# A change to a kernel

A Trainium2 kernel in raw Bass for eight cores. Each change is traced through the code before it is run; then its result is given, and at the end why.

## The inputs

From the reference program:

~~~python
D_MODEL = 1024
BATCH = 1
SEQ = 16384
DEPTH = 1
DEC_BATCH = 128
DEC_SEQ = 1
PAST_LEN = 16384
D_MIX = D_MODEL
D_ATTN = D_MIX // 2
D_POOL = D_MIX - D_ATTN
HEAD_DIM = 64
N_HEADS = D_ATTN // HEAD_DIM
N_KV_HEADS = 2
GROUP = N_HEADS // N_KV_HEADS
D_KV = N_KV_HEADS * HEAD_DIM
WINDOW = 128
BLOCK = 128
POOL_WINDOWS = (2, 4, 8, 16)
N_POOL_GROUPS = len(POOL_WINDOWS)
POOL_GROUP_DIM = D_POOL // N_POOL_GROUPS
POOL_STATE = max(POOL_WINDOWS) - 1
D_IN_PROJ = D_ATTN + 2 * D_KV + D_ATTN + D_POOL + D_POOL
EPS = 1e-6
NEG_INF = -1e30
def setup_inputs(seed: int = 0) -> dict:
    key = jax.random.key(seed)
    ks = jax.random.split(key, 16)
    f32 = jnp.float32
    return {
        "x_prompt": jax.random.normal(ks[0], (BATCH, SEQ, D_MODEL), f32),
        "x_sample": jax.random.normal(ks[1], (DEC_BATCH, DEC_SEQ, D_MODEL), f32),
        "cache_k": jax.random.normal(ks[2], (DEPTH, DEC_BATCH, WINDOW, N_KV_HEADS, HEAD_DIM), f32),
        "cache_v": jax.random.normal(ks[3], (DEPTH, DEC_BATCH, WINDOW, N_KV_HEADS, HEAD_DIM), f32),
        "state_pool": jax.random.normal(ks[4], (DEPTH, DEC_BATCH, POOL_STATE, D_POOL), f32),
        "norm_w": 1.0 + 0.02 * jax.random.normal(ks[5], (DEPTH, D_MODEL), f32),
        "w_in": jax.random.normal(ks[6], (DEPTH, D_MODEL, D_IN_PROJ), f32) * D_MODEL ** -0.5,
        "q_norm_w": 1.0 + 0.02 * jax.random.normal(ks[7], (DEPTH, HEAD_DIM), f32),
        "k_norm_w": 1.0 + 0.02 * jax.random.normal(ks[8], (DEPTH, HEAD_DIM), f32),
        "sinks": 0.5 * jax.random.normal(ks[9], (DEPTH, N_HEADS), f32),
        "w_pool": jax.random.normal(ks[10], (DEPTH, N_POOL_GROUPS, POOL_GROUP_DIM, POOL_GROUP_DIM), f32) * POOL_GROUP_DIM ** -0.5,
        "pool_scale": 1.0 + 0.02 * jax.random.normal(ks[11], (DEPTH, D_POOL), f32),
        "w_out": jax.random.normal(ks[12], (DEPTH, D_MIX, D_MODEL), f32) * D_MIX ** -0.5,
    }
~~~

## The kernel

This version passes the check below. Parts that the changes do not touch are left out, as marked.

~~~python
import numpy as np
from contextlib import ExitStack
import concourse.bass as bass
import concourse.mybir as mybir
from concourse.bass_utils import run_bass_kernel_spmd
F32 = mybir.dt.float32
BF16 = mybir.dt.bfloat16
AF = mybir.ActivationFunctionType
ALU = mybir.AluOpType
AX = mybir.AxisListType
NCORE = 8
DM = 1024
SEQ = 16384
TOK = SEQ // NCORE
TT = 512
NTILE = TOK // TT
NSMP = 128 // NCORE
NCOL = 2304
EPS = 1e-6
POOLW = (2, 4, 8, 16)
C_QW, C_KW, C_PS, C_SK, C_RC, C_DM, NCF, F_ID = 0, 1, 2, 6, 10, 74, 138, 458
NCST1, NCST = NCF + 64, 586
C_ID, C_MP, C_MC, C_MF, C_BLK = 0, 128, 256, 384, 512
K, V, U0, Q0, GA0, GP0 = 0, 1, 2, 6, 10, 14
HALO, SMP = "h", "s"
WIDTH = {HALO: 128, SMP: NSMP, 0: TT, 1: TT, 2: TT, 3: TT}
NORMW = {**WIDTH, SMP: 5 * NSMP}
XBLK = ([(0, b * 128, 128) for b in range(4)] + [(HALO, 0, 128)] + [(1, b * 128, 128) for b in range(4)]
        + [(SMP, 0, NSMP)] + [(t, b * 128, 128) for t in range(2, NTILE) for b in range(4)])
XLAST = {0: 3, HALO: 4, 1: 8, SMP: 9, 2: 13, 3: 17}
XFIRST = {0: 0, 1: 5, 2: 10, 3: 14}
XHALO, XSMP = 4, 9
XBUF = [n for n in range(18) if n not in (XHALO, XSMP)]
NX = len(XBLK)
NBANK = 4
NXB = 4
DENSE = [0, 1, 2, 3]
LAST = NTILE - 1
_CACHE = {}
SMPJ = [K] + list(range(Q0, Q0 + 4)) + list(range(U0, U0 + 4)) + list(range(GA0, GA0 + 8))
SMPV = 18 * NSMP
GATES = list(range(GP0, GP0 + 4)) + list(range(GA0, GA0 + 4))
ENGINES = ("PE", "ACT", "DVE", "POOL", "SP")
TOOK = {"group": 1.43, "nrm": 0.25, "pp": 0.42, "xt": 0.07, "sc": 0.31, "pv": 0.49, "small": 0.5}
LAG = {"z": 0.21, "nrm": 0.69, "ln": 0.02, "nq": 2.08, "pp": 2.83, "pp_out": 0.02, "out": 0.44, "xh": 1.71,
       "xt": 3.28, "xe": 0.1, "sc": 0.47, "mk": 1.43, "ea": 0.02, "el": 1.07, "eb": 2.4, "mix": 2.12}
BLOCKS = {0: (0.27, 4.18, 1.13, 4.54), 1: (0.02, 8.3, 2.69, 6.86), 2: (0.85, 6.62, 3.5, 6.99),
          3: (-0.2, 5.14, 2.66, 4.6)}
ROWS = {0: (0.01, 1.54), HALO: (6.52, -0.44), 1: (44.0, 1.52), SMP: (2.19, 0.42), 2: (3.39, 3.23), 3: (5.46, 9.03)}
WORDER = [0, 3, 4, 5, 6, 2, 1, 8, 7]
LANDED = [2.7, 11.7, 22.5, 26.0, 32.3, 38.9, 40.5, 41.4, 45.4]
X1GATE = [6, 7, 9, 9]
MISC = {"att0": 37.0, "pool0": 45.0, "snk": 14.27, "kt": 12.42, "hist": 17.02, "snu": 24.79, "spl": 29.7,
        "spp": 30.05, "ssc": 24.33, "sgs": 0.42}
START = [(0, K), (0, V), (0, Q0), (0, Q0 + 1), (HALO, K), (HALO, V), (0, Q0 + 2), (0, Q0 + 3), (0, GA0), (0, GA0 + 3),
         (0, GA0 + 1), (0, GA0 + 2), (0, U0), (HALO, U0), (0, U0 + 1), (0, U0 + 2), (0, U0 + 3), (1, V), (1, K),
         (0, GP0 + 1), (0, GP0), (0, GP0 + 2), (0, GP0 + 3), (1, Q0), (1, U0), (1, Q0 + 1), (1, U0 + 1), (1, Q0 + 2),
         (1, U0 + 2), (1, Q0 + 3), (1, U0 + 3), (SMP, K)]
BESIDE = {1: [V, K, None, Q0, None, Q0 + 1, None, U0, None, Q0 + 2, None, U0 + 2, U0 + 3, U0 + 1, None, None, Q0 + 3,
              None],
          2: [K, None, None, None, Q0, U0 + 1, V, Q0 + 1, None, None, U0 + 2, U0, Q0 + 2, None, Q0 + 3, U0 + 3, None,
              None],
          3: [None] * 16}
def is_qk(j):
    return j == K or Q0 <= j < GA0
class Line:
    def __init__(self):
        self.marks = {engine: [] for engine in ENGINES}
        self.now = 0.0
        self.due = []
        self.pool_free = 0.0
        self.banks = [[None, 0.0] for _ in range(NBANK)]
        self.bank_of, self.before = {}, {}
        self.norms = 0
    def on(self, engine, time, *step):
        self.marks[engine].append((time, step))
    def pe(self, took, *step):
        self.on("PE", self.now, *step)
        self.now += took
    def later(self, time, make, *args):
        self.due.append((time, make, args))
        self.due.sort(key=lambda d: d[0])
    def fill(self):
        while self.due and self.due[0][0] <= self.now:
            _, make, args = self.due.pop(0)
            make(self, *args)
    def pass_time(self, until=None):
        nxt = [self.due[0][0]] if self.due else []
        self.now = max(self.now, min(nxt + ([until] if until is not None else [])))
        self.fill()
    def rows_due(self, src):
        return any(make == row_transpose and XBLK[args[0]][0] == src for _, make, args in self.due)
    def arrive(self, time):
        while self.now < time:
            self.pass_time(time)
    def flush(self):
        while self.due:
            self.pass_time()
    def take_bank(self, *label):
        while True:
            free = [b for b in self.banks if b[1] is not None]
            bank = min(free, key=lambda b: b[1]) if free else None
            if bank and bank[1] <= self.now:
                break
            self.pass_time(bank[1] if bank else None)
        self.bank_of[label], self.before[label] = self.banks.index(bank), bank[0]
        bank[0], bank[1] = label, None
    def read_out(self, time, *label):
        self.banks[self.bank_of[label]][1] = time
    def steps(self, engine):
        return [step for _, step in sorted(self.marks[engine], key=lambda m: m[0])]
def norm_matmul(line, src, j):
    line.take_bank("nrm", src, j)
    line.pe(TOOK["nrm"] if src in DENSE else 0.1, "nrm", src, j)
    t = line.now
    line.on("ACT", t + LAG["ln"], "nrm", src, j)
    line.read_out(t + 1.0, "nrm", src, j)
    line.on("DVE", t + LAG["nq"], "nq", src, j)
    line.read_out(t + LAG["nq"] + 0.9, "z", src, j)
    line.norms -= 1
def pool_proj(line, src, g):
    line.take_bank("pp", src, g)
    line.pe(TOOK["pp"] if src in DENSE else 0.1, "pp", src, g)
    line.on("DVE", line.now + LAG["pp_out"], "pp", src, g)
    line.read_out(line.now + LAG["pp_out"] + 0.85, "pp", src, g)
def project(line, src, j):
    half = TOOK["group"] / 2 if src in DENSE else 2.0 if src == SMP else 0.25
    while is_qk(j) and line.norms == 2 or line.rows_due(src):
        line.pass_time()
    line.take_bank("z", src, j)
    line.pe(half, "z1", src, j)
    if src in DENSE:
# ... lines 133 to 139 left out
    else:
        line.read_out(end + LAG["z"] + 0.7, "z", src, j)
    if U0 <= j < Q0 and src in DENSE:
        g = j - U0
        start = max(end + 1.0, line.pool_free)
        line.on("POOL", start, "ps", src, g)
# ... lines 146 to 150 left out
def output(line, src, b, nh):
    line.take_bank("out", src, b, nh)
    line.pe(TOOK["group"] / 2, "out1", src, b, nh)
    line.fill()
    line.pe(TOOK["group"] / 2, "out", src, b, nh)
    line.on("DVE", line.now + LAG["out"], "out", src, b, nh)
    line.read_out(line.now + LAG["out"] + 0.9, "out", src, b, nh)
    if nh == 1:
        line.on("SP", line.now + 1.2, "out", src, b, nh)
    line.fill()
def row_transpose(line, n):
    line.take_bank("xt", n)
    line.pe(TOOK["xt"], "xt", n)
    line.on("DVE", line.now + LAG["xe"], "xe", n)
    line.read_out(line.now + LAG["xe"] + 0.85, "xt", n)
def rows_in(line, n, time):
    line.on("ACT", time, "xs", n)
    line.on("DVE", time + LAG["xh"], "xh", n)
    line.on("SP", time + LAG["xh"] + 1.5, "xh", n)
    line.later(time + LAG["xt"], row_transpose, n)
def scores(line, t, s):
    line.pe(TOOK["sc"], "sc", t, s)
    line.on("ACT", line.now + LAG["sc"], "sc", t, s)
    line.on("DVE", line.now + LAG["mk"], "mk", t, s)
def weighted(line, t, b):
    line.pe(TOOK["pv"], "pv", t, 2 * b)
    line.pe(TOOK["pv"], "pv", t, 2 * b + 1)
    end = line.now
    line.on("DVE", end + LAG["ea"], "ea", t, b)
    line.on("ACT", end + LAG["el"], "el", t, b)
    line.on("DVE", end + LAG["eb"], "eb", t, b)
    line.on("POOL", end + LAG["mix"], "eb", t, b)
def attention_block(line, t, b, base):
    first, every, second, lag = BLOCKS[t]
    time = base + first + every * b
    line.later(time, scores, t, 2 * b)
    line.later(time + second, scores, t, 2 * b + 1)
    line.later(time + lag, weighted, t, b)
def startup(line):
    for n in range(4):
        rows_in(line, n, ROWS[0][0] + ROWS[0][1] * n)
    rows_in(line, XHALO, ROWS[HALO][0])
    for b in range(4):
        attention_block(line, 0, b, MISC["att0"])
    line.pool_free = MISC["pool0"]
    for src, j in START:
        for gi in (1, 2) if (src, j) == (HALO, U0) else () if src == SMP else (j // 2,):
            line.arrive(LANDED[WORDER.index(gi)])
        project(line, src, j)
        if (src, j) == (HALO, U0):
            for i in range(4):
                rows_in(line, XFIRST[1] + i, ROWS[1][0] + ROWS[1][1] * i)
        if (src, j) == (0, GP0 + 3):
            base = line.now
            line.on("SP", base + 1.0, "xr0")
            line.on("SP", base + 12.0, "sld")
            line.on("POOL", max(base + 0.2, line.pool_free), "uh", 1)
            rows_in(line, XSMP, base + ROWS[SMP][0])
            for i in range(4):
                rows_in(line, XFIRST[2] + i, base + ROWS[2][0] + ROWS[2][1] * i)
    line.flush()
def gates(line, t):
    if t == 1:
        line.on("ACT", line.now + MISC["sgs"], "sgs")
    for j in GATES:
        project(line, t, j)
        if t == 2 and j == GP0 + 1:
            sample_merge(line)
        if t == 2 and GA0 <= j < GA0 + 2:
            output(line, SMP, 0, j - GA0)
def attention(line, t):
    nxt, prv, base = t + 1, t - 1, line.now
# ... lines 223 to 227 left out
    for b in range(4):
        attention_block(line, t, b, base)
        if t + 2 < NTILE:
            rows_in(line, XFIRST[t + 2] + b, base + ROWS[3][0] + ROWS[3][1] * b)
    if t == 1:
        sample_in(line, base)
# ... lines 234 to 239 left out
def small(line, kind, *rest):
    line.take_bank(kind, *rest)
    line.pe(TOOK["small"], kind, *rest)
    line.on("DVE", line.now + 0.25, kind, *rest)
    line.on("SP", line.now + 1.2, kind, *rest)
    line.read_out(line.now + 1.1, kind, *rest)
def sample_scores(line, hh):
    line.take_bank("ssc", hh)
    line.pe(0.5, "ssc", hh)
    line.on("ACT", line.now + 0.25, "ssc", hh)
    line.read_out(line.now + 0.9, "ssc", hh)
    line.on("DVE", line.now + 1.0, "ssc", hh)
def sample_merge(line):
    line.take_bank("sden")
    line.take_bank("sx")
    line.pe(2.4, "spv")
    line.on("DVE", line.now + 0.25, "sepi")
    line.read_out(line.now + 1.5, "sden")
    line.read_out(line.now + 1.5, "sx")
def sample_in(line, base):
    line.later(base + MISC["snk"], small, "snk")
    line.later(base + MISC["snu"], small, "snu")
    for a in range(2):
        line.later(base + MISC["kt"] + 3 * a, small, "kt", a)
        line.later(base + MISC["hist"] + 3 * a, small, "hist", a)
    for g in range(4):
        line.on("DVE", base + MISC["spl"] + 0.2 * g, "spl", g)
        line.later(base + MISC["spp"] + g, pool_proj, SMP, g)
    line.later(base + MISC["ssc"], sample_scores, 0)
    line.later(base + MISC["ssc"] + 1, sample_scores, 1)
def make_order():
    line = Line()
    startup(line)
    for t in range(1, NTILE):
        if t == LAST:
            line.on("SP", line.now + 1, "fin_kv")
            line.later(line.now + 5, small, "fin_u")
        gates(line, t)
        attention(line, t)
    return line
# ... lines 280 to 311 left out
class Queue:
    def __init__(self, handle):
        self.h = handle
        self.seen = {}
    def wait_ge(self, sem, value):
        if self.seen.get(id(sem), 0) < value:
            self.seen[id(sem)] = value
            self.h.wait_ge(sem, value)
def build_program():
    nc = bass.Bass("TRN2", target_bir_lowering=False)
    def din(name, shape):
        return nc.dram_tensor(name, list(shape), F32, kind="ExternalInput").ap()
    def dout(name, shape):
        return nc.dram_tensor(name, list(shape), F32, kind="ExternalOutput").ap()
# ... lines 326 to 328 left out
    cv = din("cv", [NSMP, 128, 128])
    sp_in = din("sp", [NSMP, 15, 512])
    w_in = din("w_in", [128, 18, 8, 128])
    w_out = din("w_out", [DM, DM])
    w_pool = din("w_pool", [4, 128, 128])
# ... lines 334 to 345 left out
    C = Counts(orders)
    nrm_list = [("z", s[1], s[2]) for s in orders["PE"] if s[0] == "nrm"]
    nth = C.nth
    N = NSMP
    with ExitStack() as es:
        def sb(name, shape, dt=F32):
            return es.enter_context(nc.sbuf_tensor(name, list(shape), dt))
        def sem(name):
            return es.enter_context(nc.semaphore(name))
        win = sb("win", [128, 18, 8, 128], BF16)
        wout = sb("wout", [128, 8, DM], BF16)
        wpool = sb("wpool", [128, 4, 128], BF16)
# ... lines 358 to 365 left out
        xr = [sb(f"xr{i}", [128, DM]) for i in range(2)]
        hn = [sb(f"hn{i}", [128, DM], BF16) for i in range(2)]
        st = [sb(f"st{i}", [128, 4]) for i in range(NXB)]
        hT = [sb(f"hT{i}", [128, 8, TT], BF16) for i in range(2)]
        hTs = sb("hT2", [128, 8, NSMP], BF16)
        sq = [sb(f"sq{i}", [128, TT], BF16) for i in range(2)]
        lnb = [sb(f"lnb{i}", [128, TT]) for i in range(2)]
        qTn = [sb(f"qTn{i}", [128, 4, TT], BF16) for i in range(2)]
        qTs = sb("qTn2", [128, 4, NSMP], BF16)
        kTn = sb("kTn", [128, 128 + TOK], BF16)
        kTf = sb("kTf", [128, 128])
        Vall = sb("Vall", [128, TOK // 128 + 1, 128], BF16)
        vlf = sb("vlf", [128, 128])
        uT = sb("uT", [128, 4, 16 + TT])
        pta = sb("pta", [128, 16 + TT])
        ptb = sb("ptb", [128, 16 + TT])
        dT = sb("dT", [128, 4, TT], BF16)
        dfix = sb("dfix", [128, 16])
        PT = [sb(f"PT{i}", [128, 2, TT], BF16) for i in range(2)]
        rden = sb("rden", [128, TT])
        mixT = [sb(f"mixT{i}", [128, 8, TT], BF16) for i in range(2)]
        ysb = [sb(f"ysb{i}", [128, DM]) for i in range(2)]
        ckb = sb("ckb", [128, NSMP, 128], BF16)
        cvb = sb("cvb", [128, NSMP, 128], BF16)
        KT = ckb
        spf = sb("spf", [120, 2, 512])
        usf = spf[0:16, 0, :]
        hs = sb("hs", [128, 4, NSMP])
        PTs = sb("PTs", [128, 2, NSMP, 4], BF16)
        pnf = sb("pnf", [16, 2, 4, NSMP])
        pnb = sb("pnb", [16, 2, 4, NSMP], BF16)
        vsf = sb("vsf", [16, 128])
        vsb = sb("vsb", [16, 128], BF16)
        ksf = sb("ksf", [16, 128])
        rdens = sb("rdens", [128, NSMP, 4])
        oTs = sb("oTs", [128, NSMP, 4])
        kTs = sb("kTs", [128, NSMP], BF16)
        kTfs = sb("kTfs", [128, NSMP])
        smp = sb("smp", [128, 12, NSMP])
        uTs, sgas, sgps = smp[:, 0:4, :], smp[:, 4:8, :], smp[:, 8:12, :]
        dTs = sb("dTs", [128, 4, NSMP], BF16)
        mixTs = sb("mixTs", [128, 8, NSMP], BF16)
        B = [es.enter_context(nc.psum_tensor(f"B{i}", [128, 512], F32)) for i in range(4)]
        BS = es.enter_context(nc.psum_tensor("BS", [128, 1024], F32))
        BPV = es.enter_context(nc.psum_tensor("BPV", [128, 512], F32))
        BDEN = es.enter_context(nc.psum_tensor("BDEN", [128, 512], F32))
        cstb = cst[:, NCF:F_ID].bitcast(BF16)
        identb = cstb[:, C_ID:C_ID + 128]
        identf = cst[:, F_ID:F_ID + 128]
        blkb = cstb[:, C_BLK:C_BLK + 128]
        mask_p = cstb[:, C_MP:C_MP + 128]
        mask_f = cstb[:, C_MF:C_MF + 128]
        mask_c = cstb[:, C_MC:C_MC + 128]
        epsc = eps1[:, 0:1]
        nw_row, one_row = sgp[0:1, 0:2, :].rearrange("p g t -> p (g t)"), sgp[0:1, 2, 0:128]
        w_out_v = w_out.rearrange("(m p) c -> p m c", p=128)
        s_cst, s_cst2, s_nw = sem("cst_in"), sem("cst2_in"), sem("nw_in")
        s_xb = [sem(f"xb_in{i}") for i in range(NXB)]
        s_xo = [sem(f"xo_in{i}") for i in range(2)]
        s_xr = [sem(f"xr_in{i}") for i in range(2)]
        s_win = [sem(f"win_in{i}") for i in range(9)]
        s_wout = [sem(f"wout_in{i}") for i in range(8)]
        s_wpool, s_ck, s_cv, s_spf = sem("wpool_in"), sem("ck_in"), sem("cv_in"), sem("spf_in")
        s_y = [sem(f"y_out{i}") for i in range(2)]
        s_misc, s_nps = sem("small_out"), sem("new_pool_row_out")
        s_ones, s_esink = sem("ones_made"), sem("esink_made")
        s_eps, s_nwp, s_nwb = sem("eps_made"), sem("nw_spread"), sem("nwb_made")
        s_ssq, s_slog, s_rstd, s_hn = sem("row_sumsq"), sem("row_log"), sem("row_rstd"), sem("hn_made")
        s_fill, s_act, s_dve = sem("bank_filled"), sem("bank_read_act"), sem("bank_read_dve")
        s_sq, s_rn = sem("sq_made"), sem("qk_rstd_made")
        s_uh, s_psum, s_shift, s_dT, s_fix = (sem("u_head_copied"), sem("pool_sums_made"), sem("pool_shift_step"),
                                              sem("dT_made"), sem("dfix_step"))
        s_sc, s_ex, s_mk, s_pv = sem("scores_filled"), sem("exp_made"), sem("mask_done"), sem("pv_filled")
        s_den, s_rlog, s_rden, s_oT, s_mixa = (sem("den_read"), sem("den_log"), sem("rden_made"), sem("oT_made"),
                                               sem("mix_attn_made"))
        s_smp = sem("smp_copied")
        s_pnb, s_rds, s_sstep, s_dTs, s_mixs = (sem("smp_pnb_made"), sem("smp_rden_step"),
                                                       sem("smp_pool_step"), sem("smp_dT_made"), sem("smp_mix_made"))
        def bank_free(q, label):
            old = line.before[label]
            if old in C.by_act:
                q.wait_ge(s_act, C.by_act[old])
            elif old is not None:
                q.wait_ge(s_dve, C.by_dve[old])
        def bank_of(label):
            return B[line.bank_of[label]]
        def half_bank(label):
            return B[line.bank_of[label]][:].bitcast(BF16)
        def x_slot(n):
            if n in (XHALO, XSMP):
                i = 0 if n == XHALO else 1
                return ysb[i], s_xo[i], 16
            i = XBUF.index(n)
            return xb[i % NXB], s_xb[i % NXB], 16 * (i // NXB + 1)
        def hT_of(src):
            return hTs if src == SMP else hT[1 if src == HALO else src % 2]
        def kcol(t):
            return 128 + t * TT
        block = es.enter_context(nc.Block())
        @block.tensor
        def _(h):
            pe = Queue(h)
            pe.wait_ge(s_nw, 16)
            pe.wait_ge(s_eps, 2)
            h.matmul(BPV[:], one_row, nw_row[:, 0:512], start=True, stop=True).then_inc(s_nwp, 1)
            h.matmul(BDEN[:], one_row, nw_row[:, 512:1024], start=True, stop=True).then_inc(s_nwp, 1)
            pe.wait_ge(s_cst, 16)
            for step in orders["PE"]:
                kind = step[0]
                if kind == "xt":
                    n = step[1]
                    rows = XBLK[n][2]
                    pe.wait_ge(s_hn, nth[("xh", n)])
                    bank_free(pe, step)
                    for k in range(8):
                        ins = h.transpose(half_bank(step)[:, k * 128:k * 128 + rows], hn[n % 2][0:rows, k * 128:(k + 1) * 128],
                                          identb[0:rows, 0:rows])
                    ins.then_inc(s_fill, 1)
                elif kind in ("z1", "z"):
                    src, j = step[1], step[2]
                    T = WIDTH[src]
                    H = hT_of(src)
                    bank = bank_of(("z", src, j))
                    half = 0 if kind == "z1" else 1
                    if (src, j) == (0, V):
                        pe.wait_ge(s_dve, C.by_dve[("xt", XFIRST[0] + 1 + 2 * half)])
                    if kind == "z1":
                        if (src, j) != (0, V):
                            pe.wait_ge(s_dve, C.by_dve[("xt", XLAST[src])])
                        for gi in range(9) if src == SMP else (1, 2) if (src, j) == (HALO, U0) else (j // 2,):
                            pe.wait_ge(s_win[gi], 16)
                        bank_free(pe, ("z", src, j))
                    if src == SMP:
                        for i in range(9 * half, 9 * half + 9):
                            for k in range(8):
                                if i < 17:
                                    h.matmul(bank[:, i * N:(i + 1) * N], win[:, SMPJ[i], k, :], H[:, k, :],
                                             start=(k == 0), stop=(k == 7))
                                else:
                                    ins = h.matmul(bank[0:N, SMPV:SMPV + 128], H[:, k, :], win[:, V, k, :],
                                                   start=(k == 0), stop=(k == 7))
                    elif (src, j) == (HALO, U0):
                        for g in range(2 * half, 2 * half + 2):
                            for k in range(8):
                                ins = h.matmul(bank[:, g * 16:(g + 1) * 16], win[:, U0 + g, k, :], H[:, k, 112:128],
                                               start=(k == 0), stop=(k == 7))
                    elif j == V:
                        nblk = T // 128
                        for bi in range(half * nblk // 2, (half + 1) * nblk // 2):
                            for k in range(8):
                                ins = h.matmul(bank[:, bi * 128:(bi + 1) * 128],
                                               H[:, k, bi * 128:bi * 128 + 128], win[:, j, k, :],
                                               start=(k == 0), stop=(k == 7))
                    else:
                        for k in range(4 * half, 4 * half + 4):
                            ins = h.matmul(bank[:, 0:T], win[:, j, k, :], H[:, k, 0:T],
                                           start=(k == 0), stop=(k == 7))
                    if kind == "z":
                        ins.then_inc(s_fill, 1)
                elif kind == "nrm":
                    src, j = step[1], step[2]
                    T = NORMW[src]
                    pe.wait_ge(s_cst2, 16)
                    pe.wait_ge(s_sq, nth[step])
                    bank_free(pe, step)
                    h.matmul(bank_of(step)[:, 0:T], blkb, sq[(nth[step] - 1) % 2][:, 0:T], start=True, stop=True).then_inc(s_fill, 1)
                elif kind == "pp":
                    src, g = step[1], step[2]
                    T = WIDTH[src]
                    pe.wait_ge(s_wpool, 16)
                    if src == SMP:
                        pe.wait_ge(s_dTs, nth[("spl", g)])
                        D = dTs
                    else:
                        pe.wait_ge(s_dT, nth[("pd", src, g)])
                        D = dT
                    bank_free(pe, step)
                    h.matmul(bank_of(step)[:, 0:T], wpool[:, g, :], D[:, g, 0:T], start=True, stop=True).then_inc(s_fill, 1)
                elif kind == "sc":
                    t, bi, pc, n = step[1], step[2] // 2, step[2] % 2, nth[step]
                    q0, kc = bi * 128, kcol(t) + bi * 128 - 128 + 128 * pc
                    pe.wait_ge(s_dve, C.by_dve[("z", t, K)])
                    pe.wait_ge(s_dve, C.by_dve[("z", t, Q0 + 3)])
                    if n > 1:
                        pe.wait_ge(s_ex, n - 1)
                    for hh in range(2):
                        hp = slice(64 * hh, 64 * hh + 64)
                        ins = h.matmul(BS[:, hh * 512:(hh + 1) * 512].rearrange("p (c q) -> p c q", c=4),
                                       kTn[hp, kc:kc + 128], qTn[t % 2][hp, :, q0:q0 + 128],
                                       start=True, stop=True, tile_position=(64 * hh, 0))
                    ins.then_inc(s_sc, 1)
# ... lines 557 to 575 left out
                elif kind in ("out1", "out"):
                    src, b, nh = step[1], step[2], step[3]
                    mx, rows = (mixTs, N) if src == SMP else (mixT[src % 2], 128)
                    bank = bank_of(("out", src, b, nh))
                    if kind == "out1":
                        if src == SMP:
                            pe.wait_ge(s_mixs, 1)
                        else:
# ... lines 584 to 607 left out
                elif kind == "snk":
                    pe.wait_ge(s_dve, C.by_dve[("z", SMP, K)])
                    bank_free(pe, step)
                    h.transpose(bank_of(step)[0:N, 0:128], kTfs[:, 0:N], identf).then_inc(s_fill, 1)
# ... lines 612 to 617 left out
                elif kind == "ssc":
                    hh = step[1]
                    hp = slice(64 * hh, 64 * hh + 64)
                    pe.wait_ge(s_dve, C.by_dve[("kt", 1)])
                    pe.wait_ge(s_dve, C.by_dve[("z", SMP, K)])
                    bank_free(pe, step)
                    bank = bank_of(step)
# ... lines 625 to 656 left out
                elif kind == "fin_u":
                    pe.wait_ge(s_act, C.by_act[("z", LAST, U0 + 3)])
                    bank_free(pe, step)
                    for g in range(4):
# ... lines 661 to 663 left out
        def _(h):
# ... lines 665 to 672 left out
            for step in orders["ACT"]:
                kind = step[0]
                if kind == "xs":
                    n = step[1]
                    rows = XBLK[n][2]
                    X, H, ST = x_slot(n)[0], hn[n % 2][:], st[n % NXB]
                    act.wait_ge(*x_slot(n)[1:])
                    if n <= 3:
                        H = mixT[1][:, 2 * n:2 * n + 2, :].rearrange("p g t -> p (g t)")
# ... lines 682 to 695 left out
                elif kind == "z":
                    src, j = step[1], step[2]
                    T = WIDTH[src]
                    bank = bank_of(step)
                    act.wait_ge(s_fill, C.filled[step])
                    if is_qk(j):
                        T = NORMW[src]
# ... lines 703 to 705 left out
                        h.activation(out=sq[i % 2][:, 0:T], in_=bank[:, 0:T], func=AF.Square).then_inc(s_sq, 1)
                        if src == SMP:
                            h.activation(out=vsf[:], in_=bank[0:N, SMPV:SMPV + 128], func=AF.Copy)
                            h.activation(out=vsb[:], in_=bank[0:N, SMPV:SMPV + 128], func=AF.Copy)
                            h.activation(out=smp[:], in_=bank[:, 5 * N:17 * N].rearrange("p (j b) -> p j b", b=N),
                                         func=AF.Copy).then_inc(s_smp, 1)
                    elif j == V:
                        vb, nblk = (0, 1) if src == HALO else (1 + src * 4, 4)
                        if src == LAST:
                            h.activation(out=vlf[:], in_=bank[:, 384:512], func=AF.Copy)
                        h.activation(out=Vall[:, vb:vb + nblk, :],
                                     in_=bank[:, 0:T].rearrange("p (b d) -> p b d", b=nblk),
                                     func=AF.Copy).then_inc(s_act, 1)
                    elif src == HALO:
                        h.activation(out=uT[:, :, 0:16], in_=bank[:, 0:64].rearrange("p (g t) -> p g t", g=4),
                                     func=AF.Copy).then_inc(s_act, 1)
                    elif j < Q0:
                        if src > 0:
                            act.wait_ge(s_uh, src)
                            act.wait_ge(s_dT, 4 * src)
                        h.activation(out=uT[:, j - U0, 16:16 + T], in_=bank[:, 0:T], func=AF.Copy).then_inc(s_act, 1)
                    else:
                        if j < GP0:
# ... lines 729 to 739 left out
                elif kind == "nrm":
                    src, j = step[1], step[2]
                    T = NORMW[src]
                    i = nth[step] - 1
                    L = lnb[i % 2]
# ... lines 745 to 773 left out
        def _(h):
# ... lines 775 to 783 left out
            for step in orders["DVE"]:
# ... lines 785 to 800 left out
                elif kind == "nq":
                    src, j = step[1], step[2]
                    T = WIDTH[src]
                    i = nth[("nrm", src, j)] - 1
                    L = lnb[i % 2]
                    bank = bank_of(("z", src, j))
                    dve.wait_ge(s_rn, i + 1)
                    if src == SMP:
                        h.scalar_tensor_tensor(out=kTs[:], in0=bank[:, 0:N], scalar=cst[:, C_KW:C_KW + 1],
                                               in1=L[:, 0:N], op0=ALU.mult, op1=ALU.mult)
# ... lines 811 to 815 left out
                    else:
                        wcol = C_KW if j == K else C_QW
                        k0 = 0 if src == HALO else kcol(src)
                        out = kTn[:, k0:k0 + T] if j == K else qTn[src % 2][:, j - Q0, :]
                        ins = h.scalar_tensor_tensor(out=out, in0=bank[:, 0:T], scalar=cst[:, wcol:wcol + 1],
                                                     in1=L[:, 0:T], op0=ALU.mult, op1=ALU.mult)
# ... lines 822 to 842 left out
                elif kind == "pp":
                    src, g = step[1], step[2]
                    T = WIDTH[src]
                    mx, sg = (mixTs, sgps) if src == SMP else (mixT[src % 2], sgp)
                    dve.wait_ge(s_fill, C.filled[step])
                    if src == SMP:
                        dve.wait_ge(s_smp, 2)
                    else:
# ... lines 851 to 875 left out
                elif kind == "out":
                    src, b, nh = step[1], step[2], step[3]
                    m = C.oblk.index((src, b))
                    rows = N if src == SMP else 128
                    dve.wait_ge(s_fill, C.filled[step])
                    dve.wait_ge(s_xr[m % 2], 16 * (m // 2 + 1))
                    if m >= 2:
                        dve.wait_ge(s_y[m % 2], 16 * (m // 2))
                    h.tensor_tensor(out=ysb[m % 2][0:rows, nh * 512:(nh + 1) * 512], in0=bank_of(step)[0:rows, :],
                                    in1=xr[m % 2][0:rows, nh * 512:(nh + 1) * 512], op=ALU.add).then_inc(s_dve, 1)
                elif kind == "kt":
                    dve.wait_ge(s_fill, C.filled[step])
                    h.tensor_copy(out=KT[:, step[1] * 8:(step[1] + 1) * 8, :],
                                  in_=half_bank(step).rearrange("p (b j) -> p b j", b=8)).then_inc(s_dve, 1)
                elif kind == "hist":
                    dve.wait_ge(s_fill, C.filled[step])
                    a = step[1]
                    for g in range(4):
                        ins = h.tensor_reduce(
                            out=hs[:, g, a * 8:(a + 1) * 8],
                            in_=bank_of(step)[:, g * 128:g * 128 + 120].rearrange("p (b t) -> p b t", t=15)[:, :, 16 - POOLW[g]:15],
                            axis=AX.X, op=ALU.add)
                    ins.then_inc(s_dve, 1)
                elif kind == "snk":
                    dve.wait_ge(s_fill, C.filled[step])
                    h.tensor_copy(out=ksf[:], in_=bank_of(step)[0:N, 0:128]).then_inc(s_dve, 1)
                elif kind == "snu":
                    dve.wait_ge(s_fill, C.filled[step])
                    h.tensor_copy(out=usf, in_=bank_of(step)[0:N, :]).then_inc(s_dve, 1)
                elif kind == "ssc":
                    hh = step[1]
                    dve.wait_ge(s_act, C.by_act[step])
                    h.tensor_tensor(out=pnb[:, hh].rearrange("p c b -> p (c b)"),
                                    in0=pnf[:, hh].rearrange("p c b -> p (c b)"), in1=cst[0:N, C_DM:C_DM + 64],
                                    op=ALU.mult).then_inc(s_pnb, 1)
                elif kind == "sepi":
                    dve.wait_ge(s_fill, C.filled[("sx",)])
                    h.tensor_tensor(out=rdens[:], in0=bank_of(("sden",))[:, 0:64].rearrange("p (b c) -> p b c", b=N),
                                    in1=esink[:].unsqueeze(1).to_broadcast([128, N, 4]), op=ALU.add).then_inc(s_dve, 1)
                    dve.wait_ge(s_dve, C.by_dve[("sden",)])
                    h.reciprocal(out=rdens[:], in_=rdens[:]).then_inc(s_rds, 1)
                    dve.wait_ge(s_rds, 1)
                    h.tensor_tensor(out=oTs[:], in0=bank_of(("sx",))[:, 0:64].rearrange("p (b c) -> p b c", b=N),
                                    in1=rdens[:], op=ALU.mult).then_inc(s_dve, 1)
                    dve.wait_ge(s_dve, C.by_dve[("sx",)])
                    dve.wait_ge(s_smp, 2)
                    h.tensor_tensor(out=mixTs[:, 0:4, 0:N], in0=oTs[:].rearrange("p b c -> p c b"), in1=sgas[:, :, 0:N],
                                    op=ALU.mult).then_inc(s_mixs, 1)
                elif kind == "spl":
                    g = step[1]
                    w_ = POOLW[g]
                    dve.wait_ge(s_dve, C.by_dve[("hist", 1)])
                    dve.wait_ge(s_smp, 1)
                    h.tensor_tensor(out=hs[:, g, :], in0=hs[:, g, :], in1=uTs[:, g, 0:N], op=ALU.add).then_inc(s_sstep, 1)
                    dve.wait_ge(s_sstep, g + 1)
                    h.scalar_tensor_tensor(out=dTs[:, g, 0:N], in0=hs[:, g, :], scalar=1.0 / w_, in1=uTs[:, g, 0:N],
                                           op0=ALU.mult, op1=ALU.subtract).then_inc(s_dTs, 1)
                elif kind == "fin_u":
                    dve.wait_ge(s_fill, C.filled[step])
                    dve.wait_ge(s_nps, 16)
                    h.tensor_copy(out=usf, in_=bank_of(step)[0:16, :]).then_inc(s_dve, 1)
        @block.gpsimd
        def _(h):
            pool = Queue(h)
            h.memset(onesb[:], 1.0).then_inc(s_ones, 1)
            pool.wait_ge(s_xb[2], 16)
            for gi in WORDER:
                h.dma_start(out=win[:, 2 * gi:2 * gi + 2], in_=w_in[:, 2 * gi:2 * gi + 2]).then_inc(s_win[gi], 16)
                if gi == WORDER[6]:
                    h.dma_start(out=wpool[:], in_=w_pool.rearrange("g c d -> c g d")).then_inc(s_wpool, 16)
            shifts = 0
            for step in orders["POOL"]:
                kind = step[0]
                if kind == "uh":
                    t = step[1]
                    pool.wait_ge(s_act, C.by_act[("z", t - 1, U0 + 3)])
                    pool.wait_ge(s_dT, 4 * t)
                    h.tensor_copy(out=uT[:, :, 0:16], in_=uT[:, :, TT:TT + 16]).then_inc(s_uh, 1)
                elif kind == "ps":
                    t, g = step[1], step[2]
                    w_ = POOLW[g]
                    pool.wait_ge(s_act, C.by_act[("z", t, U0 + g)])
                    if t > 0:
                        pool.wait_ge(s_uh, t)
                    else:
                        pool.wait_ge(s_act, C.by_act[("z", HALO, U0)])
                    if nth[step] > 1:
                        pool.wait_ge(s_dT, nth[step] - 1)
                    src_ap, sh, lo = uT[:, g, :], 1, 0
                    for i in range(g + 1):
                        dst = pta if i % 2 == 0 else ptb
                        if i > 0:
                            pool.wait_ge(s_shift, shifts)
                        ins = h.tensor_tensor(out=dst[:, lo + sh:16 + TT], in0=src_ap[:, lo + sh:16 + TT],
                                              in1=src_ap[:, lo:16 + TT - sh], op=ALU.add)
                        if i < g:
                            ins.then_inc(s_shift, 1)
                            shifts += 1
                        src_ap, lo, sh = dst, lo + sh, sh * 2
                    ins.then_inc(s_psum, 1)
                elif kind == "eb":
                    t, b = step[1], step[2]
                    pool.wait_ge(s_oT, nth[step])
                    pool.wait_ge(s_act, C.by_act[("z", t, GA0 + 3)])
                    h.tensor_tensor(out=mixT[t % 2][:, 0:4, b * 128:(b + 1) * 128],
                                    in0=rden[:].rearrange("p (c q) -> p c q", c=4),
                                    in1=sga[:, :, b * 128:(b + 1) * 128], op=ALU.mult).then_inc(s_mixa, 1)
                if step == ("uh", 1):
                    for m in range(8):
                        h.dma_start(out=wout[:, m:m + 1, :], in_=w_out_v[:, m:m + 1, :]).then_inc(s_wout[m], 16)
                    h.dma_start(out=ckb[:], in_=ck.rearrange("b j d -> j b d")).then_inc(s_ck, 16)
                    h.dma_start(out=cvb[:], in_=cv.rearrange("b j d -> j b d")).then_inc(s_cv, 16)
        @block.sync
        def _(h):
            sp = Queue(h)
            def x_rows(n):
                src, col, rows = XBLK[n]
                if src == SMP:
                    return xs_d
                r0 = 0 if src == HALO else 128 + src * TT + col
                return xh[r0:r0 + 128, :]
            def out_rows(m):
                src, b = C.oblk[m]
                if src == SMP:
                    return xs_d, ys_d, N
                r0 = src * TT + b * 128
                return xh[128 + r0:128 + r0 + 128, :], y_d[r0:r0 + 128, :], 128
            nmisc = 0
            for n in (0, 2):
                h.dma_start(out=xb[n][:], in_=x_rows(n)).then_inc(s_xb[n], 16)
            h.dma_start(out=ysb[0][:], in_=x_rows(XHALO)).then_inc(s_xo[0], 16)
            h.dma_start(out=ysb[1][0:N, :], in_=x_rows(XSMP)).then_inc(s_xo[1], 16)
            for step in orders["SP"]:
                kind = step[0]
                if kind == "xh":
                    i = XBUF.index(step[1]) + NXB if step[1] in XBUF else NX
                    if i < len(XBUF):
                        n = XBUF[i]
                        sp.wait_ge(s_hn, step[1] + 1)
                        if n >= XFIRST[1]:
                            sp.wait_ge(s_win[WORDER[X1GATE[min(n - XFIRST[1], 3)] - 1]], 16)
                        h.dma_start(out=x_slot(n)[0][:], in_=x_rows(n)).then_inc(x_slot(n)[1], 16)
                elif kind == "xr0":
                    sp.wait_ge(s_win[WORDER[8]], 16)
                    for m in range(2):
                        h.dma_start(out=xr[m][:], in_=out_rows(m)[0]).then_inc(s_xr[m], 16)
                elif kind == "out" and step[3] == 1:
                    m = C.oblk.index((step[1], step[2]))
                    _, dst, rows = out_rows(m)
                    sp.wait_ge(s_dve, C.by_dve[step])
                    h.dma_start(out=dst, in_=ysb[m % 2][0:rows, :]).then_inc(s_y[m % 2], 16)
                    if m + 2 < len(C.oblk):
                        x_src, _, rows = out_rows(m + 2)
                        h.dma_start(out=xr[m % 2][0:rows, :], in_=x_src).then_inc(s_xr[m % 2], 16)
                elif kind == "sld":
                    sp.wait_ge(s_win[WORDER[8]], 16)
                    h.dma_start(out=spf[:], in_=sp_in.rearrange("(a b) t c -> (b t) a c", a=2)).then_inc(s_spf, 16)
                    h.dma_start(out=nks_d[:, 0:127, :], in_=ck[:, 1:128, :]).then_inc(s_misc, 16)
                    h.dma_start(out=nvs_d[:, 0:127, :], in_=cv[:, 1:128, :]).then_inc(s_misc, 16)
                    h.dma_start(out=nps_d[:, 0:14, :], in_=sp_in[:, 1:15, :]).then_inc(s_misc, 16)
                    nmisc += 3
                elif kind == "snk":
                    sp.wait_ge(s_dve, C.by_dve[step])
                    sp.wait_ge(s_smp, 1)
                    h.dma_start(out=nks_d[:, 127, :], in_=ksf[:]).then_inc(s_misc, 16)
                    h.dma_start(out=nvs_d[:, 127, :], in_=vsf[:]).then_inc(s_misc, 16)
                    nmisc += 2
                elif kind == "snu":
                    sp.wait_ge(s_dve, C.by_dve[step])
                    h.dma_start(out=nps_d[:, 14, :], in_=usf).then_inc(s_nps, 16)
                elif kind == "fin_kv":
                    sp.wait_ge(s_dve, C.by_dve[("z", LAST, K)])
                    sp.wait_ge(s_act, C.by_act[("z", LAST, V)])
                    h.dma_start(out=kl_d, in_=kTf[:]).then_inc(s_misc, 16)
                    h.dma_start(out=vl_d, in_=vlf[:]).then_inc(s_misc, 16)
                    nmisc += 2
                elif kind == "fin_u":
                    sp.wait_ge(s_dve, C.by_dve[step])
                    h.dma_start(out=ul_d, in_=usf).then_inc(s_misc, 16)
                    nmisc += 1
            sp.wait_ge(s_misc, 16 * nmisc)
            sp.wait_ge(s_nps, 16)
            nout = len(C.oblk)
            sp.wait_ge(s_y[0], 16 * ((nout + 1) // 2))
            sp.wait_ge(s_y[1], 16 * (nout // 2))
    return nc
def _col_perm():
    p = list(range(512, 768))
    p += list(range(1280, 1792))
    for c in range(4):
        p += list(range(c * 64, c * 64 + 64)) + list(range((c + 4) * 64, (c + 4) * 64 + 64))
    for c in range(4):
        p += list(range(768 + c * 64, 768 + c * 64 + 64)) + list(range(768 + (c + 4) * 64, 768 + (c + 4) * 64 + 64))
    p += list(range(1792, 2304))
    return np.array(p)
def _row_perm():
    p = []
    for c in range(4):
        p += list(range(c * 64, c * 64 + 64)) + list(range((c + 4) * 64, (c + 4) * 64 + 64))
    p += list(range(512, 1024))
    return np.array(p)
def _consts(core, q_norm_w, k_norm_w, sinks, pool_scale):
    c = np.zeros((128, NCST), np.float32)
    b = np.zeros((128, 640), np.float32)
    j = np.arange(128)[:, None]
    i = np.arange(128)[None, :]
    b[:, C_ID:C_ID + 128] = np.eye(128, dtype=np.float32)
    b[:, C_MC:C_MC + 128] = (j <= i)
    b[:, C_MP:C_MP + 128] = (j >= i)
    b[:, C_MF:C_MF + 128] = 0.0 if core == 0 else (j >= i)
    b[:, C_BLK:C_BLK + 128] = ((j // 64) == (i // 64))
    c[:, NCF:F_ID] = np.ascontiguousarray(b.view(np.uint16)[:, 1::2]).view(np.float32)
    f = c
    f[:, C_QW] = np.tile(q_norm_w, 2)
    f[:, C_KW] = np.tile(k_norm_w, 2)
    f[:, C_PS:C_PS + 4] = pool_scale.reshape(4, 128).T
# ... lines 1092 to 1104 left out
def kernel(x_prompt, x_sample, cache_k, cache_v, state_pool, norm_w, w_in, q_norm_w, k_norm_w, sinks,
# ... lines 1106 to 1111 left out
    sph = f(state_pool)[0]
    w_in_p = np.ascontiguousarray(f(w_in)[0][:, _col_perm()].reshape(8, 128, 18, 128).transpose(1, 2, 0, 3))
    w_out_p = np.ascontiguousarray(f(w_out)[0][_row_perm(), :])
    w_pool_h = f(w_pool)[0]
# ... lines 1116 to 1119 left out
    for c in range(NCORE):
# ... lines 1121 to 1125 left out
        in_maps.append({
# ... lines 1127 to 1129 left out
            "cv": np.ascontiguousarray(cvh[c * NSMP:(c + 1) * NSMP]),
            "sp": np.ascontiguousarray(sph[c * NSMP:(c + 1) * NSMP]),
            "w_in": w_in_p, "w_out": w_out_p, "w_pool": w_pool_h,
            "cst": _consts(c, f(q_norm_w)[0], f(k_norm_w)[0], f(sinks)[0], f(pool_scale)[0]),
            "nw": f(norm_w)[0][None, :],
        })
    res = run_bass_kernel_spmd(nc, in_maps, core_ids=list(range(NCORE)))
    R = res.results
# ... lines 1138 to 1148 left out
~~~

## The check

Each version is built for the chip and then run in the instruction-level simulator with its race detector on. The run must end, and the outputs must be finite and agree with the reference within bounds. A version can fail by a data race, a semaphore race, a deadlock, NaN or inf, wrong values, a read of memory that it has not written, or a refusal by the build. The simulator fills memory that was never written with NaN and refuses most reads of bytes that still belong to an earlier tile.

## Change 1, to the kernel above

~~~diff
--- before.py
+++ after.py
@@ -423,7 +423,7 @@
         s_xb = [sem(f"xb_in{i}") for i in range(NXB)]
         s_xo = [sem(f"xo_in{i}") for i in range(2)]
         s_xr = [sem(f"xr_in{i}") for i in range(2)]
-        s_win = [sem(f"win_in{i}") for i in range(9)]
+        s_win = [sem(f"win_in{i}") for i in range(18)]
         s_wout = [sem(f"wout_in{i}") for i in range(8)]
         s_wpool, s_ck, s_cv, s_spf = sem("wpool_in"), sem("ck_in"), sem("cv_in"), sem("spf_in")
         s_y = [sem(f"y_out{i}") for i in range(2)]
@@ -492,8 +492,8 @@
                     if kind == "z1":
                         if (src, j) != (0, V):
                             pe.wait_ge(s_dve, C.by_dve[("xt", XLAST[src])])
-                        for gi in range(9) if src == SMP else (1, 2) if (src, j) == (HALO, U0) else (j // 2,):
-                            pe.wait_ge(s_win[gi], 16)
+                        for jw in range(18) if src == SMP else range(U0, Q0) if (src, j) == (HALO, U0) else (j,):
+                            pe.wait_ge(s_win[jw], 16)
                         bank_free(pe, ("z", src, j))
                     if src == SMP:
                         for i in range(9 * half, 9 * half + 9):
@@ -940,7 +940,8 @@
             h.memset(onesb[:], 1.0).then_inc(s_ones, 1)
             pool.wait_ge(s_xb[2], 16)
             for gi in WORDER:
-                h.dma_start(out=win[:, 2 * gi:2 * gi + 2], in_=w_in[:, 2 * gi:2 * gi + 2]).then_inc(s_win[gi], 16)
+                for j in (2 * gi, 2 * gi + 1):
+                    h.dma_start(out=win[:, j:j + 1], in_=w_in[:, j:j + 1]).then_inc(s_win[j], 16)
                 if gi == WORDER[6]:
                     h.dma_start(out=wpool[:], in_=w_pool.rearrange("g c d -> c g d")).then_inc(s_wpool, 16)
             shifts = 0
@@ -1013,10 +1014,10 @@
                         n = XBUF[i]
                         sp.wait_ge(s_hn, step[1] + 1)
                         if n >= XFIRST[1]:
-                            sp.wait_ge(s_win[WORDER[X1GATE[min(n - XFIRST[1], 3)] - 1]], 16)
+                            sp.wait_ge(s_win[2 * WORDER[X1GATE[min(n - XFIRST[1], 3)] - 1] + 1], 16)
                         h.dma_start(out=x_slot(n)[0][:], in_=x_rows(n)).then_inc(x_slot(n)[1], 16)
                 elif kind == "xr0":
-                    sp.wait_ge(s_win[WORDER[8]], 16)
+                    sp.wait_ge(s_win[2 * WORDER[8] + 1], 16)
                     for m in range(2):
                         h.dma_start(out=xr[m][:], in_=out_rows(m)[0]).then_inc(s_xr[m], 16)
                 elif kind == "out" and step[3] == 1:
@@ -1028,7 +1029,7 @@
                         x_src, _, rows = out_rows(m + 2)
                         h.dma_start(out=xr[m % 2][0:rows, :], in_=x_src).then_inc(s_xr[m % 2], 16)
                 elif kind == "sld":
-                    sp.wait_ge(s_win[WORDER[8]], 16)
+                    sp.wait_ge(s_win[2 * WORDER[8] + 1], 16)
                     h.dma_start(out=spf[:], in_=sp_in.rearrange("(a b) t c -> (b t) a c", a=2)).then_inc(s_spf, 16)
                     h.dma_start(out=nks_d[:, 0:127, :], in_=ck[:, 1:128, :]).then_inc(s_misc, 16)
                     h.dma_start(out=nvs_d[:, 0:127, :], in_=cv[:, 1:128, :]).then_inc(s_misc, 16)
~~~

### Trace

1. The hunks, in order.
 - Hunk 1: `s_win` grows from 9 semaphores to 18, named `win_in0` to `win_in17`.
 - Hunk 2: in the PE "z1" branch the wait loop runs over column blocks `jw` on `s_win[jw]` instead of over pairs `gi`.
 - Hunk 3: on the Pool queue each pair load of `win` becomes two loads, one per block `j`, each with its own semaphore.
 - Hunk 4: the SP wait before an x row load moves to index `2 * WORDER[...] + 1`.
 - Hunk 5: the same remapping for "xr0".
 - Hunk 6: the same for "sld".
 - No buffer, PSUM bank or compute instruction changes.

2. Semaphore count. The printed allocations are: cst, cst2, nw 3; xb 4; xo 2; xr 2; win 18; wout 8; wpool, ck, cv, spf 4; y 2; misc, nps 2; ones, esink 2; eps, nwp, nwb 3; ssq, slog, rstd, hn 4; fill, act, dve 3; sq, rn 2; the pooling five 5; sc, ex, mk, pv 4; den to mixa 5; smp 1; the last five 5. The sum is 79. The Trainium skill's overview gives 256 hardware semaphores per NeuronCore, of which some are reserved; nine more fit. Names stay distinct through `f"win_in{i}"`.

3. Coverage of the loads. `WORDER = [0, 3, 4, 5, 6, 2, 1, 8, 7]` holds each of 0 to 8 once. First trip gi=0: j=0, 1. Second, gi=3: j=6, 7. Sixth, gi=2: j=4, 5. Last, gi=7: j=14, 15. All of 0 to 17 are written exactly once, so `win` is filled as before. The slices are `win[:, j:j+1]`, shape [128, 1, 8, 128], and `w_in[:, j:j+1]`, the same shape; the source is fp32 and the destination bf16. The cast stays on the Pool queue, which the skill's DMA page requires for a casting DMA. Each partition's run is 1024 elements: 4096 bytes read and 2048 written, contiguous on both sides.

4. Does one semaphore receive two DMAs, so that a partial count could meet a wait? Each `s_win[j]` gets one `.then_inc(s_win[j], 16)` and is waited on at 16. Under the DMA page, SWDGE posts one increment from each of 16 engines, and only the full 16 says that the data landed. With a single source and a threshold of 16, nothing else can fill the count. Reusing one pair semaphore for both halves would have been exposed; separate semaphores avoid that.

5. PE waits, ordinary blocks. START begins (0,K): `range` is not taken, the tuple is `(j,)` = (0,), wait `s_win[0]` at 16; the matmuls read `win[:, 0, k, :]`. Next (0,V): j=1, waits `s_win[1]`; the V branch reads `win[:, 1, k, :]`. This is the place where the old code relied on the pair wait already seen: `Queue.seen` would have skipped the second wait. Now it is keyed by `id(sem)` and `s_win[1]` is another object, so the wait is really issued. A middle trip, (0,GA0+3): j=13, waits `s_win[13]`, reads block 13. The last GP, (0,GP0+3): j=17, waits `s_win[17]`, the top index of 18.

6. The second half, kind "z", has no weight wait. It reads the same `win[:, j]` as "z1" of the same (src, j), later on the same PE queue whose wait has been passed. The `jw` name also matters: had the loop used `j`, the following `bank_free(pe, ("z", src, j))` and `win[:, j, k, :]` would have read the loop's last value. With `jw` they keep `step[2]`.

7. The packed forms. (HALO,U0) reads `win[:, U0 + g, k, :]` for g=0..3, blocks 2 to 5; `range(U0, Q0)` is range(2, 6), the same four. Its z1 handles g=0, 1 and its z g=2, 3, both behind the one set of waits. SMP reads `SMPJ[i]` for i below 17: block 0, then 6 to 9, 2 to 5, 10 to 17, plus `win[:, V]`. That is all 18, and `range(18)` waits for all. The conditional expression parses right to left as in the old line: SMP first, then HALO with U0, otherwise the tuple. (HALO,K) and (HALO,V) take the tuple with blocks 0 and 1, already seen.

8. Later tiles, for example (1,Q0), j=6: the wait is skipped because PE saw `s_win[6]` at 16 for (0,Q0). No later write to `win` is printed, so the earlier wait still orders the read.

9. SP indices. For n=5, `X1GATE[0] - 1` = 5, `WORDER[5]` = 2, semaphore 5. n=6: WORDER[6]=1, semaphore 3. n=7 and beyond: WORDER[8]=7, semaphore 15. "xr0" and "sld" use 15 too. All are below 18.

10. Is an order lost because these SP waits name the odd block only? DMAs on one queue need not complete in order. The accesses behind these waits do not touch `win`: they fill `xb`, `xr` and `spf`, and in "sld" also `nks_d`, `nvs_d` and `nps_d`. Reuse of an `xb` slot is ordered by `sp.wait_ge(s_hn, step[1] + 1)`; "xr0" is the first load into `xr`; `spf` has its first printed write in "sld". So these waits only pace the loads and carry no weight data dependency.

11. Could a cycle arise? Pool waits only for `s_xb[2]`, whose load SP issues before its step loop, then issues all eighteen loads before any step of `orders["POOL"]`. None of these eighteen loads depends on PE or on a gated x row. PE, waiting for a block, and SP, waiting for 3, 5 or 15, wait on transfers that are always issued. The hangs page warns of too many descriptors for the Pool carveout; with long contiguous rows the added loads have 128 row runs each, against 2048 short runs in the existing `ckb` load, so the growth is modest.

12. In the Pool function `j` is a fresh local and no later printed Pool line reads it. Lines that are left out in `project`, `attention` and the PE, ACT and DVE blocks are unseen; any wait there on an old pair index would still index a valid semaphore, and nothing is assumed beyond that.

13. Weighing. No printed fault remains. The riskiest new access is PE's read of block 1 in (0,V), now landing separately from block 0; it is closed by `pe.wait_ge(s_win[jw], 16)` with jw=1. The remaining risk lies in unseen uses of `s_win`. The forecast is that the version gives the same values and passes.

Verdict before the run: it passes the check (chance of passing: 95 in 100).

### Result

The version passed the check. It also gave the right result on a Trainium2 chip.

## Why change 1 passed

A near version failed with a semaphore race:

~~~text
SemaphoreRace: PE (I-88) waits for semaphore $111 win_in0 >= 16, which can be met by Pool (I-3142) (incremented it to 16) and also by Pool (I-3143) (incremented it to 32): on hardware the wait may pass after either.
~~~

From that version to this one (the hunks that bear on the fault; 2 others are left out):

~~~diff
--- before.py
+++ after.py
@@ -424,5 +424,5 @@
         s_xo = [sem(f"xo_in{i}") for i in range(2)]
         s_xr = [sem(f"xr_in{i}") for i in range(2)]
-        s_win = [sem(f"win_in{i}") for i in range(9)]
+        s_win = [sem(f"win_in{i}") for i in range(18)]
         s_wout = [sem(f"wout_in{i}") for i in range(8)]
         s_wpool, s_ck, s_cv, s_spf = sem("wpool_in"), sem("ck_in"), sem("cv_in"), sem("spf_in")
@@ -493,8 +493,6 @@
                         if (src, j) != (0, V):
                             pe.wait_ge(s_dve, C.by_dve[("xt", XLAST[src])])
-                        for gi in range(9) if src == SMP else (1, 2) if (src, j) == (HALO, U0) else ():
-                            pe.wait_ge(s_win[gi], 32)
-                        if src != SMP:
-                            pe.wait_ge(s_win[j // 2], 16 * (j % 2 + 1))
+                        for jw in range(18) if src == SMP else range(U0, Q0) if (src, j) == (HALO, U0) else (j,):
+                            pe.wait_ge(s_win[jw], 16)
                         bank_free(pe, ("z", src, j))
                     if src == SMP:
@@ -944,5 +942,5 @@
             for gi in WORDER:
                 for j in (2 * gi, 2 * gi + 1):
-                    h.dma_start(out=win[:, j:j + 1], in_=w_in[:, j:j + 1]).then_inc(s_win[gi], 16)
+                    h.dma_start(out=win[:, j:j + 1], in_=w_in[:, j:j + 1]).then_inc(s_win[j], 16)
                 if gi == WORDER[6]:
                     h.dma_start(out=wpool[:], in_=w_pool.rearrange("g c d -> c g d")).then_inc(s_wpool, 16)
~~~

The change splits each pair load of `win` into two DMAs, so the easiest break was a semaphore shared by the two halves. In the version that passed, each block has its own: `.then_inc(s_win[j], 16)` is the only printed increment of that semaphore, and PE waits `pe.wait_ge(s_win[jw], 16)` for exactly the blocks that it reads: `(j,)` ordinarily, `range(U0, Q0)` for blocks 2 to 5, `range(18)` for the sample step.

The near version kept `.then_inc(s_win[gi], 16)` for both halves and had PE wait `16 * (j % 2 + 1)`. For (0, K) that is `win_in0 >= 16`. The message names PE I-88 for this wait, and Pool I-3142 and I-3143, which raise the count to 16 and 32. The message does not name the blocks, but `win_in0` is `s_win[0]`, and in the near version only the two loads of gi = 0 increment it: those of blocks 0 and 1, in that order.

The deciding rule is in the message, that the wait may pass after either, and in the Trainium skill's DMA page: nothing orders two DMAs across the 16 engines, and two DMAs in flight on one semaphore let one's early engine completions fill the count for the other. So 16 does not prove that block 0 has landed. With one DMA per semaphore, 16 can mean only that DMA's full completion. The near version on a chip: not run.

The trace in hindsight. The forecast was right. Step 4 decided it: one DMA per `s_win[j]`, waited on at its full 16, and it foresaw that a shared pair semaphore "would have been exposed", which the near version's message confirms for a wait at 16; the step is too broad in that a wait for the total of 32 would have been safe on a shared semaphore. Steps 5 and 7 add that PE waits for every block it reads. The recounts hold: 79 semaphores, 18 blocks loaded once each, 4096 bytes read and 2048 written per partition. Step 1 miscounts: it numbers six hunks where the diff prints five, since the x row wait and the "xr0" wait stand in one hunk; the six edits that it describes are right, and nothing rests on the count. Step 12 rested on left-out lines; the pass settles that doubt for the check, and the chip run gave the right result too. The descriptor growth in step 11 was argued only by comparison with the `ckb` load; no fault from it appeared in either run.

To carry over. When one DMA is split into several that may be in flight together, check that each has its own semaphore, or that every wait on a shared one asks for the total of all of them; a threshold for the first alone does not identify which landed.
